# A change to a kernel

A Trainium2 kernel in Tile for eight cores. Each change is traced through the code before it is run; then its result is given, and at the end why.

## The inputs

From the reference program:

~~~python
D_MODEL = 1024
BATCH = 1
SEQ = 2048
DEPTH = 1
N_MIXERS = 4
EPS = 1e-6
CONV_WIDTH = 31
HGRN_EXPAND = 128
HGRN_HEADS = D_MODEL // HGRN_EXPAND
HGRN_CHUNK = 64
POOL_WINDOWS = (2, 4, 8, 16)
POOL_GROUPS = len(POOL_WINDOWS)
POOL_DIM = D_MODEL // POOL_GROUPS
SB_HEADS = 16
SB_HEAD_DIM = D_MODEL // SB_HEADS
SB_BLOCK = 128
MOE_GROUPS = 4
MOE_EXPERTS_PER_GROUP = 8
MOE_EXPERTS = MOE_GROUPS * MOE_EXPERTS_PER_GROUP
MOE_TOP_K = 2
MOE_HIDDEN = D_MODEL // 2
MOE_BLOCK = 128
kernel_name = "hybrid_interleaved_conv_hgrn2_pool_stickbreak_hmoe"
_drawn_inputs = setup_float32
def setup_float32(seed: int = 0) -> dict:
    key = jax.random.key(0)
    ks = iter(jax.random.split(key, 40))
    def nrm(shape, scale):
        return jax.random.normal(next(ks), shape, jnp.float32) * scale
    D = D_MODEL
    NA, NB, NC, ND = (_n_layers_of(m) for m in range(N_MIXERS))
    inv = D ** -0.5
    E, F = MOE_EXPERTS, MOE_HIDDEN
    return {
        "x": nrm((BATCH, SEQ, D), 1.0),
        "c": nrm((BATCH, D), 1.0),
        "ada_w": nrm((DEPTH, D, 6 * D), 0.5 * inv),
        "ada_b": nrm((DEPTH, 6 * D), 0.02),
        "norm_mix_g": 1.0 + nrm((DEPTH, D), 0.05),
        "norm_ffn_g": 1.0 + nrm((DEPTH, D), 0.05),
        "final_g": 1.0 + nrm((D,), 0.05),
        "conv_w_in": nrm((NA, D, 2 * D), inv),
        "conv_b_in": nrm((NA, 2 * D), 0.02),
        "conv_w_dw": nrm((NA, CONV_WIDTH, D), CONV_WIDTH ** -0.5),
        "conv_b_dw": nrm((NA, D), 0.02),
        "conv_ln_g": 1.0 + nrm((NA, D), 0.05),
        "conv_ln_b": nrm((NA, D), 0.02),
        "conv_w_out": nrm((NA, D, D), inv),
        "hgrn_w_in": nrm((NB, D, 4 * D), inv),
        "hgrn_lb_logits": nrm((DEPTH, D), 0.5),
        "hgrn_norm_g": 1.0 + nrm((NB, D), 0.05),
        "hgrn_w_out": nrm((NB, D, D), inv),
        "pool_w": nrm((NC, POOL_GROUPS, POOL_DIM, POOL_DIM), POOL_DIM ** -0.5),
        "pool_b": nrm((NC, D), 0.02),
        "pool_scale": 1.0 + nrm((NC, D), 0.1),
        "sb_w_qkv": nrm((ND, D, 3 * D), inv),
        "sb_w_out": nrm((ND, D, D), inv),
        "moe_w_rg": nrm((DEPTH, D, MOE_GROUPS), inv),
        "moe_b_rg": nrm((DEPTH, MOE_GROUPS), 0.01),
        "moe_w_re": nrm((DEPTH, D, E), inv),
        "moe_b_re": nrm((DEPTH, E), 0.01),
        "moe_w_gate": nrm((DEPTH, E, D, F), inv),
        "moe_w_up": nrm((DEPTH, E, D, F), inv),
        "moe_w_down": nrm((DEPTH, E, F, D), F ** -0.5),
    }
def setup_float32(seed=0):
    import zlib
    import numpy as np
    out = dict(_drawn_inputs(seed))
    spreads = {}
    factors = {'ada_b': 2.886,
     'norm_mix_g': 4.592,
     'norm_ffn_g': 3.051,
     'conv_b_in': 8.0,
     'conv_b_dw': 7.935,
     'conv_ln_g': 4.365,
     'conv_ln_b': 8.0,
     'moe_b_rg': 8.0,
     'moe_b_re': 8.0}
    for name, (base, spread) in spreads.items():
        noise = np.random.default_rng([zlib.crc32(name.encode()), seed]).standard_normal(out[name].shape)
        drawn = base * np.exp(spread * noise) if base else spread * noise
        out[name] = __import__('jax').numpy.asarray(drawn.astype(out[name].dtype))
    for name, factor in factors.items():
        out[name] = (out[name] * factor).astype(out[name].dtype)
    return out
def setup_inputs():
    return {k: jnp.asarray(v).astype(jnp.bfloat16) for k, v in setup_float32(0).items()}
~~~

## The kernel

This version passes the check below. Parts that the changes do not touch are left out, as marked.

~~~python
import numpy as np
from concourse import mybir
import concourse.bass as bass
from concourse.libnrt import PhysicalAddress, get_dma_mask_from_physical, logical_to_physical_core_id
BF = mybir.dt.bfloat16
F32 = mybir.dt.float32
F16 = mybir.dt.float16
I32 = mybir.dt.int32
U32 = mybir.dt.uint32
AX = ("core_a", "core_b", "hbm")
ALU = mybir.AluOpType
AF = mybir.ActivationFunctionType
GROUP = [list(range(8))]
EPS = 1e-6
NEG = -1e30
def input_shard_spec():
    return {"ada_w": (None, None, AX)}
def kernel(tc, ins, outs):
    nc = tc.nc
    out = outs[0]
    V, S, G, T = nc.vector, nc.scalar, nc.gpsimd, nc.tensor
    pid = nc.partition_id()
    tab = np.zeros((8, 128, 2), np.float32)
    for r in range(8):
        tab[r, :, 0] = r
        tab[r, :, 1] = 1.0 if r else 0.0
    tab_d = nc.inline_tensor(tab)
    id_d = nc.inline_tensor(np.eye(128, dtype=np.float32))
    tri_d = nc.inline_tensor(np.triu(np.ones((128, 128), np.float32), 1))
    hbuf = nc.dram_tensor("hbuf", [2048, 1024], BF)
    ybuf = nc.dram_tensor("ybuf", [2048, 1024], BF)
    rbuf = nc.dram_tensor("rbuf", [2048, 1024], BF)
    ubuf = nc.dram_tensor("ubuf", [1024, 292], F16)
    keep = tc.sbuf_pool(name="keep", bufs=1)
    kp = keep.__enter__()
    def kt(shape, dt, name):
        return kp.tile(shape, dt, name=name)
    pidt = kt([128, 2], F32, "pidt")
    id32 = kt([128, 128], F32, "id32")
    id16 = kt([128, 128], F16, "id16")
    idb = kt([128, 128], BF, "idb")
    tri16 = kt([128, 128], F16, "tri16")
    tri32 = kt([128, 128], F32, "tri32")
    ones32 = kt([128, 128], F32, "ones32")
    ones16 = kt([128, 128], F16, "ones16")
    onesb = kt([128, 128], BF, "onesb")
    nc.scalar.dma_start(out=id32[:], in_=id_d[:, :])
    V.tensor_copy(id16[:], id32[:])
    V.tensor_copy(idb[:], id32[:])
    V.memset(ones32[:], 1.0)
    V.memset(ones16[:], 1.0)
    V.memset(onesb[:], 1.0)
    tiny = kt([1, 8], F32, "tiny")
    V.memset(tiny[:], 0.0)
    S.activation(tiny[:], tiny[:], AF.Sigmoid)
    mhalf = kt([128, 4], F32, "mhalf")
    V.memset(mhalf[:], -0.5)
    def rsqrt(ap):
        G.tensor_tensor(ap, ap, mhalf[:, 0:ap.shape[-1]], ALU.pow)
    W = []
    for g in range(4):
        W.append([None, None, None])
    for g in range(2):
        W[g] = [kt([128, 8, 512], BF, f"wg{g}"), kt([128, 8, 512], BF, f"wu{g}"), kt([128, 4, 1024], BF, f"wd{g}")]
    wr = kt([128, 8, 36], BF, "wr")
    br = kt([1, 36], BF, "br")
    xo = kt([128, 2, 1024], BF, "xo")
    A2b = kt([128, 1024], F32, "A2b")
    B2b = kt([128, 1024], F32, "B2b")
    modT = kt([128, 48], F32, "modT")
    VT = kt([128, 128], F32, "VT")
    A2 = kt([128, 8], F32, "A2")
    wr32 = kt([128, 8, 36], F32, "wr32")
    wrA = kt([128, 8, 36], F32, "wrA")
    br32 = kt([1, 36], F32, "br32")
    browb = kt([128, 36], F32, "browb")
    SL = [kt([128, 512], F16, f"sl{i}") for i in range(2)]
    ysb = [kt([128, 1024], BF, f"ysb{i}") for i in range(6)]
    zz = kt([128, 512], BF, "zz")
    bcol = kt([128, 5, 8], F32, "bcol")
    bhi = kt([128, 5, 8], F16, "bhi")
# ... lines 82 to 84 left out
    wob = r1p.tile([128, 8, 1024], BF, name="wob")
    wo = wob[:].bitcast(F16)
    yT = r1p.tile([128, 8, 256], F16, name="yT")
    r2 = tc.sbuf_pool(name="r2", bufs=1, side="right")
    r2p = r2.__enter__()
    win = r2p.tile([128, 8, 2048], BF, name="win")
    hT = r2p.tile([128, 8, 289], F16, name="hT")
    U = r2p.tile([128, 8, 292], F16, name="U")
    U4 = r2p.tile([128, 8, 4, 284], F16, name="U4")
    wdT = r2p.tile([128, 8, 32], BF, name="wdT")
    wS = r2p.tile([128, 4, 8, 8], BF, name="wS")
    i4 = r2p.tile([128, 32], BF, name="i4")
    g1h = r2p.tile([128, 1024], F16, name="g1h")
    D = r2p.tile([128, 8, 4, 8, 32], BF, name="D")
# ... lines 99 to 102 left out
    ada = cp.tile([128, 8, 768], BF, name="ada")
    vrow = cp.tile([128, 128], BF, name="vrow")
    xh = cp.tile([32, 1024], BF, name="xh")
    wdr = cp.tile([31, 1024], BF, name="wdr")
# ... lines 107 to 114 left out
    def load_vec(n, q):
        ap = ins[n]
        src = ap[:] if len(ap.shape) == 1 else ap[0, :]
        cnt = dict(vecs)[n]
        q.dma_start(out=vrow[off[n]:off[n] + cnt, :], in_=src.rearrange("(k p) -> k p", p=128))
    crow = cp.tile([8, 128], BF, name="crow")
    hoff = ((pid + 7) % 8) * 256 + 224
    def load_ada(h):
        nc.sync.dma_start(out=ada[:, 4 * h:4 * h + 4, :],
                          in_=ins["ada_w"][0, 512 * h:512 * h + 512, :].rearrange("(k p) f -> p k f", p=128))
    nc.sync.dma_start(out=crow[:], in_=ins["c"][0, :].rearrange("(k p) -> k p", p=128))
    load_ada(0)
    nc.sync.dma_start(out=xo[:], in_=ins["x"][0, bass.ds(pid * 256, 256), :].rearrange("(i p) f -> p i f", p=128))
    nc.sync.dma_start(out=xh[:], in_=ins["x"][0, bass.ds(hoff, 32), :])
    load_ada(1)
    nc.scalar.dma_start(out=pidt[:], in_=tab_d[bass.ds(pid, 1), :, :].rearrange("a p c -> p (a c)"))
# ... lines 131 to 136 left out
    def load_win(c):
        for half in range(2):
            c0 = half * 1024 + c * 256
            nc.sync.dma_start(out=win[:, :, c0:c0 + 256], in_=w_in[:, c0:c0 + 256].rearrange("(k p) f -> p k f", p=128))
    load_win(0)
    def load_w(g, n):
        src = ins[("moe_w_gate", "moe_w_up", "moe_w_down")[n]]
        nc.sync.dma_start(out=W[g][n][:], in_=src[0, bass.ds(pid + g * 8, 1), :, :].rearrange("a (k p) f -> p (a k) f", p=128))
    def rowcast(halves, items):
        for n, dst in items:
            for h in range(2):
                for kk in range(4):
                    k = 4 * h + kk
                    for x, src in enumerate((bhi, blo)):
                        T.matmul(halves[h][:, kk * 128:(kk + 1) * 128], src[:, n, k:k + 1].to_broadcast([128, 128]), id16[:],
                                 start=(x == 0), stop=(x == 1))
                S.activation(dst[:, h * 512:(h + 1) * 512], halves[h], AF.Copy)
    with tc.psum_pool(name="psA", bufs=1) as pp:
        pm = pp.tile([128, 2, 512], F32, name="pm")
        pcv = pp.tile([128, 256], BF, name="pcv")
        T.transpose(pcv[:, 128:136], crow[:], idb[0:8, 0:8])
        cT = cp.tile([128, 8], F32, name="cT")
        V.tensor_copy(cT[:], pcv[:, 128:136])
        sg = cp.tile([128, 8], F32, name="csg")
        S.activation(sg[:], cT[:], AF.Sigmoid)
        cs = cp.tile([128, 8], F32, name="cs")
        V.tensor_tensor(cs[:], cT[:], sg[:], ALU.mult)
        chl = cp.tile([128, 8, 2], F16, name="chl")
# ... lines 165 to 171 left out
        mymod = cp.tile([128, 6], F32, name="mymod")
        V.tensor_reduce(mymod[:], pm[:, :, 0:12].rearrange("p h (t n) -> p t h n", n=2), mybir.AxisListType.XY, ALU.add)
        amod = cp.tile([128, 8, 6], F32, name="amod")
        V.tensor_copy(win[0:1, 0, 256:262], mymod[0:1, :])
        for c in range(1, 4):
            load_win(c)
        nc.sync.dma_start(out=wob[:], in_=ins["conv_w_out"][0].rearrange("(k p) f -> p k f", p=128))
        nc.sync.dma_start(out=wr[:, :, 0:4], in_=ins["moe_w_rg"][0].rearrange("(k p) f -> p k f", p=128))
        nc.sync.dma_start(out=wr[:, :, 4:36], in_=ins["moe_w_re"][0].rearrange("(k p) f -> p k f", p=128))
        nc.sync.dma_start(out=br[:, 0:4], in_=ins["moe_b_rg"][:, :])
        nc.sync.dma_start(out=br[:, 4:36], in_=ins["moe_b_re"][:, :])
        pw = pp.tile([128, 8, 32], BF, name="pwd")
        for k in range(8):
# ... lines 185 to 187 left out
        ss = cp.tile([128, 3], F32, name="ss")
        V.memset(ss[:], 1.0)
        jk = cp.tile([128, 1024], BF, name="jkp")
# ... lines 191 to 193 left out
        rs = cp.tile([128, 3], F32, name="rs")
        V.tensor_scalar(rs[:], ss[:], 1.0 / 1024, EPS, ALU.mult, ALU.add)
        rsqrt(rs[:])
        xs = cp.tile([128, 3, 1024], F16, name="xs")
        V.tensor_scalar(xs[:, 0, :], xo[:, 0, :], rs[:, 0:1], None, ALU.mult)
        S.activation(xs[:, 1, :], xo[:, 1, :], AF.Copy, scale=rs[:, 1:2])
        V.tensor_scalar(xs[0:32, 2, :], xh[:], rs[0:32, 2:3], None, ALU.mult)
        for t_ in [zz] + SL + ysb:
            tc.keep_in_program_order(V.memset(t_[:], 0.0))
        px = [pp.tile([128, 2, 512], F16, name=f"px{kk}") for kk in range(4)]
# ... lines 204 to 217 left out
        A1 = cp.tile([128, 8], F32, name="A1")
        V.scalar_tensor_tensor(A1[:], sc1, 1.0, VT[:, off["norm_mix_g"]:off["norm_mix_g"] + 8], ALU.add, ALU.mult)
        V.tensor_copy(hT[:, :, 288], sh1)
        for k in range(8):
            if k in (1, 4, 6):
                S.activation(hT[:, k, 0:288], px[k // 2][:, k % 2, 0:288], AF.Copy, scale=A1[:, k:k + 1])
            else:
                V.tensor_scalar(hT[:, k, 0:288], px[k // 2][:, k % 2, 0:288], A1[:, k:k + 1], None, ALU.mult)
        V.scalar_tensor_tensor(A2[:], sc2, 1.0, VT[:, off["norm_ffn_g"]:off["norm_ffn_g"] + 8], ALU.add, ALU.mult)
# ... lines 227 to 239 left out
        for k in range(8):
            (V if k in (0, 1, 3) else G).tensor_tensor(
                D[:, k], i4[:, None, None, :].to_broadcast([128, 4, 8, 32]), wS[:, :, k, :, None].to_broadcast([128, 4, 8, 32]), ALU.mult)
    r3.__exit__(None, None, None)
    r4 = tc.sbuf_pool(name="r4", bufs=1, side="right")
    r4p = r4.__enter__()
    y16 = r4p.tile([128, 8, 256], F16, name="y16")
    ysq = r4p.tile([128, 8, 256], BF, name="ysq")
    rl = r4p.tile([128, 2, 2, 128], F16, name="rl")
    st = r4p.tile([128, 4, 2], F32, name="st")
    z16 = r4p.tile([128, 128], F16, name="z16")
# ... lines 251 to 255 left out
    Y = [ppc.tile([128, 2, 256], F32, name=f"Y{i}") for i in range(4)]
# ... lines 257 to 260 left out
    def conv(u):
        for m_ in range(8):
            for i in range(4):
                T.matmul(units[u][32 * i:32 * i + 32, :], D[:, u, i, m_, :], U4[:, u, i, 4 * m_:4 * m_ + 256],
                         start=(m_ == 0), stop=(m_ == 7), tile_position=(0, 32 * i))
        V.tensor_scalar(y16[:, u, :], units[u], bdw[:, u:u + 1], None, ALU.add)
        S.activation(ysq[:, u, :], units[u], AF.Square, bias=bdw[:, u:u + 1])
    with tc.psum_pool(name="psB", bufs=2) as pp:
        for ct in range(8):
            pa = pp.tile([128, 289], F32, name="pa")
            pg = pp.tile([128, 289], F32, name="pg")
# ... lines 272 to 274 left out
            bb = wk2.tile([128, 2], F32, name="bb")
            V.tensor_tensor(bb[:, 1:2], pg[:, 288:289], bin_[:, 8 + ct:9 + ct], ALU.add)
            sgt = wk2.tile([128, 288], F32, name="sgt")
# ... lines 278 to 280 left out
            V.tensor_scalar(U[:, ct, 0:32], U[:, ct, 0:32], pidt[:, 1:2], None, ALU.mult)
            nc.sync.dma_start(out=ubuf[ct * 128:ct * 128 + 128, :], in_=U[:, ct, :])
            if ct in (1, 3, 5, 6, 7):
                c0 = ct - 1 if ct < 6 else ct
                for s_ in range(4):
                    q = G if ct < 6 else (nc.sync, nc.scalar)[s_ % 2]
                    q.dma_start(out=U4[32 * s_:32 * s_ + 32, c0:ct + 1, :, :].rearrange("c k i x -> c (k i) x"),
                                      in_=ubuf[c0 * 128:ct * 128 + 128, s_ + 2:s_ + 286].rearrange("(k c) x -> c k x", c=32))
# ... lines 289 to 295 left out
    V.tensor_copy(W[0][0][0:1, 0, 0:8], U4[0:1, 7, 0, 0:8])
    tc.keep_in_program_order(V.memset(zz[0:1, 0:8], 0.0))
    for n in range(8):
        nc.sync.dma_start(out=ybuf[256 * n:256 * n + 256, :].rearrange("(p c) (h f) -> p (c h) f", p=128, h=2),
                          in_=zz[:, None, :].to_broadcast([128, 4, 512]))
    for g, n in ((0, 0), (0, 1), (0, 2), (1, 0), (1, 1)):
        load_w(g, n)
    with tc.psum_pool(name="psD", bufs=1) as pp:
        pst = pp.tile([128, 4], F32, name="pst")
        plt = pp.tile([128, 2, 2, 128], F32, name="pln")
        RC = [pp.tile([128, 512], F32, name=f"rc{i}") for i in range(2)]
        T.matmul(pst[:], z16[:], ones16[:, 0:4], start=True, stop=False)
        def stats(u):
            for t in range(2):
                for x, (src, one) in enumerate(((y16, ones16), (ysq, onesb))):
                    T.matmul(pst[:, 2 * x + t:2 * x + t + 1], src[:, u, t * 128:(t + 1) * 128], one[:, 0:1], start=False,
                             stop=(u == 7 and x == 1 and t == 1))
# ... lines 313 to 318 left out
        tc.keep_in_program_order(V.tensor_copy(br32[:], br[:]))
        tc.keep_in_program_order(V.tensor_tensor(wrA[:], wr32[:], A2[:, :, None].to_broadcast([128, 8, 36]), ALU.mult))
        T.matmul(RC[0][:, 0:36], ones32[0:1, :], br32[:], start=True, stop=False)
        for k in range(8):
            T.matmul(RC[0][:, 0:36], bcol[:, 2, k:k + 1].to_broadcast([128, 128]), wr32[:, k, :], start=False, stop=(k == 7))
        tc.keep_in_program_order(V.tensor_copy(browb[:], RC[0][:, 0:36]))
        for u in range(6, 8):
# ... lines 326 to 337 left out
        for t in range(2):
            dl = wk2.tile([128, 2, 128], F32, name="dl")
# ... lines 340 to 345 left out
        for t in range(2):
            c = slice(128 * t, 128 * t + 128)
            zc = wk2.tile([128, 8, 128], F16, name="zc")
            tc.keep_in_program_order(V.tensor_tensor(zc[:], y16[:, :, c], rl[:, t, 0:1, :].to_broadcast([128, 8, 128]), ALU.mult))
            tc.keep_in_program_order(V.tensor_tensor(zc[:], zc[:], rl[:, t, 1:2, :].to_broadcast([128, 8, 128]), ALU.add))
            for u in range(8):
                S.activation(yT[:, u, c], zc[:, u, :], AF.Silu, scale=lng[:, u:u + 1], bias=lnb[:, u:u + 1])
# ... lines 353 to 358 left out
    x2 = lp.tile([128, 2, 1024], F32, name="x2")
    hi = lp.tile([128, 2, 1024], BF, name="hi")
    for g in range(2, 4):
        W[g] = [lp.tile([128, 8, 512], BF, name=f"wg{g}"), lp.tile([128, 8, 512], BF, name=f"wu{g}"), lp.tile([128, 4, 1024], BF, name=f"wd{g}")]
# ... lines 363 to 372 left out
    g2h, fgb = lp.tile([128, 1024], F16, name="g2h"), A2b
    junk2 = wk.tile([128, 1024], BF, name="junk2")
    gp = wk.tile([128, 2, 8], F32, name="gp")
    V.memset(gp[:], NEG)
    V.memset(route[:], 0.0)
    with tc.psum_pool(name="psE", bufs=1) as pp, \
            tc.collective(replica_groups=GROUP, shared_outs=[hbuf[:, :], aroute[:]], sems=2) as cc:
        po = [[pp.tile([128, 512], F32, name=f"po{i}{n}") for n in range(2)] for i in range(2)]
        s2s = [wk.tile([128, 1], F32, name="s2") for _ in range(2)]
        def normed(i):
            h2 = wk.tile([128, 1024], F32, name="h2")
            for n in range(2):
                c = slice(n * 512, (n + 1) * 512)
                tc.keep_in_program_order(V.scalar_tensor_tensor(h2[:, c], po[i][n][:], s2s[i][:], A2b[:, c], ALU.mult, ALU.mult))
                tc.keep_in_program_order(V.tensor_tensor(hi[:, i, c], h2[:, c], B2b[:, c], ALU.add))
        def spread(i, q):
            cc.remote_dma_broadcast_einops(hbuf[:, :].rearrange("(x R p) f -> x p R f", R=8, p=64)[2 * i + q], hi[64 * q:64 * q + 64, i, :],
                                           remote_sem=cc.sems[0], repeat="R p f -> S p R f")
# ... lines 391 to 396 left out
        hlT = [wk.tile([128, 8, 128], F32, name="hlT") for _ in range(2)]
        plx = pp.tile([128, 72], F32, name="pl")
        pl = [plx[:, 36 * i:36 * i + 36] for i in range(2)]
        for i in range(2):
            sq = wk.tile([128, 2], F32, name="sq")
            V.tensor_copy(x2[:, i, 0:512], po[i][0][:])
            S.activation(junk2[:, 0:512], po[i][0][:], AF.Square, accum_out=sq[:, 0:1])
            S.activation(x2[:, i, 512:1024], po[i][1][:], AF.Copy)
            S.activation(junk2[:, 0:512], po[i][1][:], AF.Square, accum_out=sq[:, 1:2])
            s2 = s2s[i]
            V.tensor_tensor(s2[:], sq[:, 0:1], sq[:, 1:2], ALU.add)
            V.tensor_scalar(s2[:], s2[:], 1.0 / 1024, EPS, ALU.mult, ALU.add)
            rsqrt(s2[:])
            for n in range(2):
                pt = pp.tile([128, 4, 128], F32, name=f"pt{(2 * i + n) % 3}")
                for k in range(4):
                    T.transpose(pt[:, k, :], x2[:, i, (4 * n + k) * 128:(4 * n + k + 1) * 128], id32[:])
                if n:
                    V.tensor_copy(hlT[i][:, 4:8], pt[:])
                else:
                    S.activation(hlT[i][:, 0:4], pt[:], AF.Copy)
            if i == 0:
                normed(0)
                spread(0, 0)
            for k in range(8):
                T.matmul(pl[i], hlT[i][:, k, :], wrA[:, k, :], start=(k == 0), stop=(k == 7))
        L = wk.tile([128, 2, 36], F32, name="L")
        for i in range(2):
            V.scalar_tensor_tensor(L[:, i, :], pl[i], s2s[i][:], browb[:], ALU.mult, ALU.add)
        V.tensor_copy(gp[:, :, 0:4], L[:, :, 0:4])
        gm = wk.tile([128, 2, 8], F32, name="gm")
        gi = wk.tile([128, 2, 8], U32, name="gi")
        for i in range(2):
            V.max(gm[:, i, :], gp[:, i, :])
        for i in range(2):
            V.max_index(gi[:, i, :], gm[:, i, :], gp[:, i, :])
        V.tensor_copy(route[:, :, 0], gi[:, :, 0])
        oh = wk.tile([128, 2, 4], F32, name="oh")
        V.tensor_tensor(oh[:], iota4[:, None, 0:4].to_broadcast([128, 2, 4]), route[:, :, 0:1].to_broadcast([128, 2, 4]), ALU.is_equal)
        ing4 = wk.tile([128, 2, 4, 8], F32, name="ing4")
        V.tensor_tensor(ing4[:], L[:, :, 4:36].rearrange("p i (g e) -> p i g e", g=4), oh[:, :, :, None].to_broadcast([128, 2, 4, 8]), ALU.mult)
        ing = wk.tile([128, 2, 8], F32, name="ing")
        V.tensor_reduce(ing[:], ing4[:].rearrange("p i g e -> p i e g"), mybir.AxisListType.X, ALU.add)
        v8 = wk.tile([128, 2, 8], F32, name="v8")
        i8 = wk.tile([128, 2, 8], U32, name="i8")
        for i in range(2):
            V.max(v8[:, i, :], ing[:, i, :])
        for i in range(2):
            V.max_index(i8[:, i, :], v8[:, i, :], ing[:, i, :])
        V.tensor_copy(route[:, :, 1:3], i8[:, :, 0:2])
        cc.remote_dma_broadcast_einops(aroute[:].rearrange("p r i f -> p r (i f)"), route[:].rearrange("p i f -> p (i f)"),
                                       remote_sem=cc.sems[1], repeat="R p f -> S p R f")
        tc.keep_in_program_order(V.tensor_copy(hi[64:128, 0, 0:2], hi[64:128, 0, 0:2]))
        spread(0, 1)
        normed(1)
        for q in range(2):
            spread(1, q)
        for n, dst in ((3, g2h), (4, fgb)):
            for h in range(2):
                pt = pp.tile([128, 4, 128], F32, name=f"pt{(2 * n + h) % 3}")
                for kk in range(4):
                    for x, src in enumerate((bhi, blo)):
                        tc.keep_in_program_order(T.matmul(
                            pt[:, kk, :], src[:, n, 4 * h + kk:4 * h + kk + 1].to_broadcast([128, 128]), id16[:],
                            start=(x == 0), stop=(x == 1)))
                tc.keep_in_program_order(S.activation(dst[:, h * 512:(h + 1) * 512], pt[:].rearrange("p a b -> p (a b)"), AF.Copy))
        tc.keep_in_program_order(V.tensor_tensor(dd[:, :, 0:4], gp[:, :, 0:4], gm[:, :, 0:1].to_broadcast([128, 2, 4]), ALU.subtract))
        V.tensor_tensor(dd[:, :, 4], v8[:, :, 0], v8[:, :, 1], ALU.subtract)
        V.tensor_tensor(dd[:, :, 5], v8[:, :, 1], v8[:, :, 0], ALU.subtract)
        S.activation(sp[:], dd[:], AF.Tanh, scale=0.5)
        cc.wait_inc(cc.sems[1], 16, acquire=[aroute[:]])
        cc.wait_inc(cc.sems[0], 64, acquire=[hbuf[:, :]])
    wpool.__exit__(None, None, None)
    r1.__exit__(None, None, None)
    mpool = tc.sbuf_pool(name="moe", bufs=1)
    mp = mpool.__enter__()
    xg = mp.tile([128, 12, 1024], BF, name="xg")
    xsT = [mp.tile([128, 8, 512], BF, name=f"xsT{i}") for i in range(2)]
    hid = [mp.tile([128, 4, 512], BF, name=f"hid{i}") for i in range(2)]
    psG = tc.psum_pool(name="psG", bufs=1)
    psg = psG.__enter__()
    PG = [psg.tile([128, 512], F32, name=f"pgt{i}") for i in range(2)]
    PU = [psg.tile([128, 512], F32, name=f"put{i}") for i in range(2)]
    PD = [psg.tile([128, 512], F32, name=f"pdt{i}") for i in range(2)]
    S.activation(hid[0][0:1, 0, 0:8], zz[0:1, 0:8], AF.Silu)
    io128 = kt([128, 128], F32, "io128")
    G.iota(io128[:], [[1, 128]], base=0, channel_multiplier=0, allow_small_or_imprecise_dtypes=True)
    io16 = kt([128, 128], F16, "io16")
    V.tensor_copy(io16[:], io128[:])
    tok1 = kt([128, 16], F32, "tok1")
    G.iota(tok1[:], [[64, 8], [1024, 2]], base=1, channel_multiplier=1, allow_small_or_imprecise_dtypes=True)
    G.tensor_scalar(tok1[64:128, :], tok1[64:128, :], 448.0, None, ALU.add)
    gofs = kt([128, 16, 4], F32, "gofs")
    G.iota(gofs[:], [[0, 16], [512, 4]], base=1, channel_multiplier=0, allow_small_or_imprecise_dtypes=True)
    cofs = kt([1, 4, 4], F32, "cofs")
    G.iota(cofs[:], [[0, 4], [128, 4]], base=0, channel_multiplier=0, allow_small_or_imprecise_dtypes=True)
    rt = aroute[:].rearrange("p r i f -> p (r i) f")
    m = kt([128, 17, 4], F16, "m")
    V.memset(m[:], 0.0)
    pos = kt([128, 16, 4], F32, "pos")
    tot = kt([1, 4], F32, "tot")
    cnt = kt([1, 4, 4], I32, "cnt")
    flag = kt([1, 2], I32, "flag")
    qofs = kt([128, 16], F32, "qofs")
    G.iota(qofs[:], [[128, 8], [0, 2]], base=1, channel_multiplier=0, allow_small_or_imprecise_dtypes=True)
    q1 = kt([128, 16], F32, "q1")
    mf = kt([128, 16, 4], F16, "mf")
    gidx = kt([128, 16], I32, "gidx")
    sidx = kt([128, 16], I32, "sidx")
    ipool = tc.sbuf_pool(name="idx", bufs=1)
    ip = ipool.__enter__()
    it = {}
    def itile(shape, dt, name):
        if name not in it:
            it[name] = ip.tile(shape, dt, name=name)
        return it[name]
    def positions(ps):
        mine = itile([128, 16], F16, "mine")
        m2 = itile([128, 16], F16, "m2")
        V.tensor_scalar(mine[:], rt[:, :, 1], pidt[:, 0:1], None, ALU.is_equal)
        V.tensor_scalar(m2[:], rt[:, :, 2], pidt[:, 0:1], None, ALU.is_equal)
        V.tensor_tensor(mine[:], mine[:], m2[:], ALU.add)
        V.tensor_tensor(mf[:], iota4[:, None, 0:4].to_broadcast([128, 16, 4]), rt[:, :, 0:1].to_broadcast([128, 16, 4]), ALU.is_equal)
        V.tensor_tensor(m[:, 0:16, :], mf[:], mine[:, :, None].to_broadcast([128, 16, 4]), ALU.mult)
        pc = ps[:, 0:68].rearrange("p (j g) -> p j g", g=4)
        T.matmul(pc, tri16[:], m[:], start=True, stop=False)
        for j in range(16):
            T.matmul(pc[:, j + 1:17, :], ones16[:], m[:, j:j + 1, :].to_broadcast([128, 16 - j, 4]), start=False, stop=(j == 15))
        V.tensor_copy(pos[:], pc[:, 0:16, :])
        S.activation(tot[:], pc[0:1, 16, :], AF.Copy)
        pq = ps[:, 68:84]
        T.matmul(pq, tri16[:], mine[:], start=True, stop=False)
        T.matmul(pq[:, 1:16:2], ones16[:], mine[:, 0:16:2], start=False, stop=True)
    def sendrows(ps):
        pq = ps[:, 68:84]
        qs = itile([128, 16], F32, "qs")
        V.tensor_tensor(q1[:], pq, qofs[:], ALU.add)
        V.tensor_scalar(qs[:], pq, 128.0, 896.0, ALU.is_ge, ALU.mult)
        V.tensor_tensor(q1[:], q1[:], qs[:], ALU.add)
    def counts():
        eq = itile([128, 2, 2, 8], F32, "eq")
        tc.keep_in_program_order(V.tensor_tensor(eq[:], iota4[:, None, None, :].to_broadcast([128, 2, 2, 8]), route[:, :, 1:3, None].to_broadcast([128, 2, 2, 8]),
                        ALU.is_equal))
        ind = itile([128, 2, 8], F16, "ind")
        V.tensor_tensor(ind[:], eq[:, :, 0, :], eq[:, :, 1, :], ALU.add)
        i8 = itile([128, 16, 8], F16, "i8")
        i9 = itile([128, 16, 8], F16, "i9")
        for t_, f in ((i8, 1), (i9, 2)):
            tc.keep_in_program_order(V.tensor_tensor(
                t_[:], iota4[:, None, :].to_broadcast([128, 16, 8]), rt[:, :, f:f + 1].to_broadcast([128, 16, 8]), ALU.is_equal))
        V.tensor_tensor(i8[:], i8[:], i9[:], ALU.add)
        pe = itile([128, 16, 4, 8], F16, "pe")
        V.tensor_tensor(pe[:], mf[:, :, :, None].to_broadcast([128, 16, 4, 8]), i8[:, :, None, :].to_broadcast([128, 16, 4, 8]), ALU.mult)
        sn = itile([128, 2, 4], F32, "sn")
        tc.keep_in_program_order(V.tensor_scalar(sn[:], sp[:, :, 0:4], -1.0, 1.0, ALU.mult, ALU.add))
        V.tensor_scalar(sp[:], sp[:], 1.0, None, ALU.add)
# ... lines 553 to 560 left out
    def flags(pe, eq, ind):
        pr = PD[0][:, 0:16].rearrange("p (i c) -> p i c", i=2)
        T.matmul(pr, tri16[:], ind[:], start=True, stop=False)
        T.matmul(pr[:, 1, :], ones16[:], ind[:, 0, :], start=False, stop=True)
        V.tensor_tensor(eq[:], eq[:], pr[:, :, None, :].to_broadcast([128, 2, 2, 8]), ALU.mult)
        rp = itile([128, 2, 2], F32, "rp")
        V.tensor_reduce(rp[:], eq[:], mybir.AxisListType.X, ALU.add)
        rq = itile([128, 2, 2], F32, "rq")
        V.tensor_scalar(rq[:], rp[:], 128.0, 896.0, ALU.is_ge, ALU.mult)
        V.scalar_tensor_tensor(rp[:], route[:, :, 1:3], 128.0, rp[:], ALU.mult, ALU.add)
        V.tensor_tensor(rq[:], rq[:], rp[:], ALU.add)
        V.tensor_copy(ri[:], rq[:])
        pn = PD[1][0:1, 0:256]
        for i in range(2):
            T.matmul(pn.rearrange("p (d x) -> p d x", d=8), ones16[:, 0:1],
                     pe[:].rearrange("p (d i) g c -> p d i (g c)", i=2)[:, :, i, :], start=(i == 0), stop=(i == 1))
        ce = itile([1, 32], F32, "ce")
        cp = itile([1, 64], F32, "cp")
        V.tensor_reduce(ce[:], pn.rearrange("p (d x) -> p x d", d=8), mybir.AxisListType.X, ALU.add)
        V.tensor_reduce(cp[:].rearrange("p (d c) -> p d c", d=8), pn.rearrange("p (d g c) -> p d c g", d=8, g=4), mybir.AxisListType.X, ALU.add)
        fl = itile([1, 2], F32, "fl")
        V.tensor_reduce(fl[:, 0:1], ce[:], mybir.AxisListType.X, ALU.max)
        V.tensor_reduce(fl[:, 1:2], cp[:], mybir.AxisListType.X, ALU.max)
        V.tensor_scalar(fl[:, 0:1], fl[:, 0:1], 512.0, None, ALU.is_gt)
        V.tensor_scalar(fl[:, 1:2], fl[:, 1:2], 128.0, None, ALU.is_gt)
        V.tensor_copy(flag[:], fl[:])
    def build(r, pp):
        mm = itile([128, 16, 4], F32, "mm")
        V.scalar_tensor_tensor(mm[:], pos[:], 512.0 * (r + 1), m[:, 0:16, :], ALU.is_lt, ALU.mult)
        if r:
            V.scalar_tensor_tensor(mm[:], pos[:], 512.0 * r, mm[:], ALU.is_ge, ALU.mult)
        tt = itile([128, 16, 4], F32, "tt")
        V.scalar_tensor_tensor(tt[:], pos[:], -512.0 * r, gofs[:], ALU.add, ALU.add)
        V.tensor_tensor(tt[:], tt[:], mm[:], ALU.mult)
        slot = itile([128, 16], F32, "slot")
        V.tensor_reduce(slot[:], tt[:], mybir.AxisListType.X, ALU.add)
        sloti = itile([128, 16], I32, "sloti")
        V.tensor_scalar(sloti[:], slot[:], -1.0, None, ALU.add)
        hi7 = itile([128, 16], I32, "hi7")
        V.tensor_scalar(hi7[:], sloti[:], 7, None, ALU.logical_shift_right)
        lo7 = itile([128, 16], I32, "lo7")
        V.tensor_scalar(lo7[:], sloti[:], 127, None, ALU.bitwise_and)
        lo7f = itile([128, 16], F32, "lo7f")
        V.tensor_copy(lo7f[:], lo7[:])
        lo7h = itile([128, 16], F16, "lo7h")
        V.tensor_copy(lo7h[:], lo7[:])
        oB = itile([128, 16, 16], F16, "oB")
        V.tensor_tensor(oB[:], io128[:, None, 0:16].to_broadcast([128, 16, 16]), hi7[:, :, None].to_broadcast([128, 16, 16]), ALU.is_equal)
        oBt = itile([128, 16, 2, 16], F16, "oBt")
        oA = itile([128, 16, 128], F16, "oA")
        for j in range(13, 16):
            G.tensor_scalar(oA[:, j, :], io16[:], lo7f[:, j:j + 1], None, ALU.is_equal)
        for x, (v_, eng) in enumerate(((tok1, V), (q1, G))):
            eng.tensor_tensor(oBt[:, :, x, :], oB[:], v_[:, :, None].to_broadcast([128, 16, 16]), ALU.mult)
        for j in (slice(0, 7), slice(7, 13)):
            w = j.stop - j.start
            V.tensor_tensor(oA[:, j, :], io16[:, None, :].to_broadcast([128, w, 128]), lo7h[:, j, None].to_broadcast([128, w, 128]), ALU.is_equal)
        cf = itile([1, 4, 4], F32, "cf")
        tr_ = itile([1, 4], F32, "totr")
        tc.keep_in_program_order(V.tensor_scalar(tr_[:], tot[:], -512.0 * r, None, ALU.add))
        V.tensor_tensor(cf[:], tr_[:, :, None].to_broadcast([1, 4, 4]), cofs[:], ALU.is_gt)
        V.tensor_scalar(cf[:], cf[:], 127.0, 1.0, ALU.mult, ALU.add)
        V.tensor_scalar(cf[:, :, 0], tr_[:], 1.0, 512.0, ALU.max, ALU.min)
        V.tensor_copy(cnt[:], cf[:])
        pi = pp.tile([128, 2, 16], F32, name="pi")
        for j in range(16):
            T.matmul(pi[:], oA[:, j, :], oBt[:, j], start=(j == 0), stop=(j == 15))
        V.tensor_scalar(gidx[:], pi[:, 0, :], -1.0, 0.0, ALU.add, ALU.max)
        V.tensor_scalar(sidx[:], pi[:, 1, :], -1.0, None, ALU.add)
    ENG = ((T, mybir.EngineType.PE), (S, mybir.EngineType.Activation), (V, mybir.EngineType.DVE))
    def chunk(c):
        G.indirect_dma_start(xg[:, c % 12, :], None, hbuf[:, :], bass.IndirectOffsetOnAxis(ap=gidx[:, c:c + 1], axis=0))
    def widths(engs, gs=range(4)):
        for eng, et in engs:
            for g in gs:
                _, ns = nc.values_load_multi_w_load_instructions(cnt[0:1, g, :], engines=(et,), min_val=1, max_val=512,
                                                                  skip_runtime_bounds_check_because="clamped to 1..512 where computed")
                reg = eng.shape_register
                eng.move_shape([reg(4 * g + c) for c in range(4)], [[(1, ns[0])]] + [[(1, n), (128, 4)] for n in ns[1:]])
                if eng is T:
                    eng.move_shape([reg(16 + 3 * g + c) for c in range(3)], [[(1, n)] for n in ns[1:]])
                elif eng is V:
                    eng.move_shape([reg(16 + 2 * g + x) for x in range(2)], [[(1, ns[2]), (w, 8)] for w in (128, 512)])
                else:
                    eng.move_shape([reg(16 + 4 * g + x) for x in range(4)],
                                   [[(1, n), (w, 8)] for n in (ns[1], ns[3]) for w in (128, 512)])
    def fold(g, eng, ks):
        for k in ks:
            tc.keep_in_program_order(eng.tensor_tensor(W[g][2][:, k, 512:1024], W[g][2][:, k, 512:1024], g2h[:, 512:1024], ALU.mult))
    def experts(pt, key, first=False):
        sh = lambda ap, eng, i: ap.shape_from_register(eng.shape_register(i))
        ycount = [0]
        pts = [pt_[:] for pt_ in pt] + [pd[:].bitcast(BF).rearrange("p (k m) -> p k m", k=8) for pd in PD]
        def trans(g, c):
            p_ = pts[c % (2 if g else 4)]
            f = (lambda ap: sh(ap, T, 15 + 3 * g + c)) if c else (lambda ap: ap)
            for k in range(8):
                T.matmul(f(p_[:, k, :]), xg[:, (4 * g + c) % 12, k * 128:(k + 1) * 128], f(idb[:]), start=True, stop=True, is_transpose=True)
            dst = xsT[g % 2][:, :, c * 128:(c + 1) * 128]
            if c % 2:
                S.activation(sh(dst, S, 17 + 4 * g + c - 1), sh(p_, S, 16 + 4 * g + c - 1), AF.Copy)
            elif c:
                V.tensor_copy(sh(dst, V, 17 + 2 * g), sh(p_, V, 16 + 2 * g))
            else:
                V.tensor_copy(dst, p_)
        def gate_up(g, hook=None):
            for mt in range(4):
                pg, pu, sl = PG[mt % 2], PU[mt % 2], SL[mt % 2]
                for ps, w in ((pg, W[g][0]), (pu, W[g][1])):
                    for k in range(8):
                        T.matmul(sh(ps[:], T, 4 * g), w[:, k, mt * 128:(mt + 1) * 128], sh(xsT[g % 2][:, k, :], T, 4 * g),
                                 start=(k == 0), stop=(k == 7))
                S.activation(sh(sl[:], S, 4 * g), sh(pg[:], S, 4 * g), AF.Silu)
                V.tensor_tensor(hid[g % 2][:, mt, :], pu[:], sl[:], ALU.mult)
                if hook and mt == 1:
                    hook()
        def down(g, c):
            f = (lambda ap, eng: sh(ap, eng, 4 * g + c)) if c else (lambda ap, eng: ap)
            y = ysb[ycount[0] % 6]
            pd = (PD, (PG[0], PU[0]))[c % 2]
            ycount[0] += 1
            for h in range(2):
                for mt in range(4):
                    T.matmul(f(pd[h][:], T), hid[g % 2][:, mt, c * 128:(c + 1) * 128], f(W[g][2][:, mt, h * 512:(h + 1) * 512], T),
                             start=(mt == 0), stop=(mt == 3))
                if h:
                    S.activation(f(y[:, 512:1024], S), f(pd[h][:], S), AF.Copy)
                else:
                    V.tensor_tensor(y[:, 0:512], pd[h][:], g2h[:, 0:512], ALU.mult)
            sc = G.indirect_dma_start(ybuf[:, :], bass.IndirectOffsetOnAxis(ap=sidx[:, 4 * g + c:4 * g + c + 1], axis=0), y[:], None,
                                      bounds_check=2047, oob_is_err=False)
            tc.declare_no_dep(sc.ins, group=key, reason="distinct rows")
            tc.add_to_no_dep_group(key, sc.ins)
        for c in range(4):
            trans(0, c)
        for c in range(12, 16):
            chunk(c)
        if first:
            fold(1, G, range(4))
            cs = counts()
        gate_up(0, (lambda: flags(*cs)) if first else None)
        for g in range(4):
            for todo in ((trans, 0), (trans, 1), (down, 3), (down, 2), (trans, 2), (down, 1), (trans, 3), (down, 0)):
                if todo[0] is down:
                    down(g, todo[1])
                elif g < 3:
                    trans(g + 1, todo[1])
            if first and not g:
                tc.keep_in_program_order(G.tensor_copy(W[3][0][0:1, 0, 0:8], zz[0:1, 0:8]))
                for n in range(3):
                    load_w(3, n)
            if first and g < 2:
                fold(g + 2, G, range(4))
            if g < 3:
                gate_up(g + 1)
    with tc.psum_pool(name="psF", bufs=1) as pp:
        ps = pp.tile([128, 512], F32, name="ps")
        positions(ps)
        sendrows(ps)
        build(0, pp)
        for c in range(12):
            chunk(c)
        for g, n in ((1, 2), (2, 0)):
            G.tensor_copy(W[g][n][0:1, 0, 0:8], xg[0:1, 11, 0:8])
        for g, n in ((1, 2), (2, 0), (2, 1), (2, 2)):
            load_w(g, n)
        fold(0, V, range(4))
        widths(ENG[1:])
        for g in range(4):
            widths(ENG[:1], (g,))
            for t_ in ((PG + PU)[2 * (g % 2):2 * (g % 2) + 2], (PD[g % 2],))[0] + ([PD[g]] if g < 2 else []):
                tc.keep_in_program_order(T.matmul(t_[:], zz[:, 0:128], zz[:], start=True, stop=True))
    with tc.psum_pool(name="psH", bufs=1) as pp:
        experts([pp.tile([128, 8, 128], BF, name=f"ptx{i}") for i in range(2)], "sc0", True)
    over = nc.values_load(flag[0:1, 0:1], min_val=0, max_val=1)
    with tc.If(over > 0):
        for r in range(1, 4):
            with tc.psum_pool(name=f"psF{r}", bufs=1) as pp:
                build(r, pp)
                for c in range(12):
                    chunk(c)
                widths(ENG)
            with tc.psum_pool(name=f"psH{r}", bufs=1) as pp:
                experts([pp.tile([128, 8, 128], BF, name=f"ptx{r}{i}") for i in range(2)], f"sc{r}")
    ipool.__exit__(None, None, None)
    psG.__exit__(None, None, None)
    mpool.__exit__(None, None, None)
    with tc.sbuf_pool(name="fin", bufs=1, side="right") as fp, tc.psum_pool(name="psZ", bufs=1) as pp:
        dw = fp.tile([128, 2, 2, 128], F16, name="dw")
        for i in range(2):
            for n in range(2):
                V.tensor_scalar(dw[:, i, n, :], id16[:], wgt[:, i, n:n + 1], None, ALU.mult)
        orecv = fp.tile([128, 8, 2, 1024], BF, name="orecv")
        yy = [[fp.tile([128, 1024], BF, name=f"y{i}{n}") for n in range(2)] for i in range(2)]
        oo = [fp.tile([128, 1024], BF, name=f"oo{i}") for i in range(2)]
        with tc.collective(replica_groups=GROUP, shared_outs=[rbuf[:, :], orecv[:]], sems=6) as cc:
            def back(h):
                r_ = slice(1024 * h, 1024 * h + 1024)
                cc.remote_dma_broadcast_einops(rbuf[r_, :].rearrange("(R t) f -> R t f", R=8), ybuf[r_, :], remote_sem=cc.sems[h],
                                               rearrange="R (S t) f -> S R t f")
            back(0)
            more = nc.values_load(flag[0:1, 1:2], min_val=0, max_val=1)
            with tc.If(more > 0):
# ... lines 764 to 769 left out
            P = tc.keep_in_program_order
            P(cc.rebase())
            for i in range(2):
                acc = fp.tile([128, 1024], F32, name=f"acc{i}")
                accf = acc
                jk = fp.tile([128, 1024], BF, name="jk")
                s3 = fp.tile([128, 3], F32, name=f"s3{i}")
                hs = [slice(0, 512), slice(512, 1024)]
                for h, c in enumerate(hs):
                    pf = pp.tile([128, 512], F32, name=f"pf{i}{h}")
# ... lines 780 to 791 left out
                for arm in tc.SwitchCoreId([mybir.EngineType.Pool, mybir.EngineType.SP], n=128):
# ... lines 793 to 797 left out
                    for h, c in enumerate(hs):
# ... lines 799 to 801 left out
                        if rank:
                            cc.remote_dma(orecv[:, rank, i, c], oo[i][:, c], remote_sem=sem, pid=pas[0].pnc,
                                          routing_id=pas[0].rid, dma_engine_mask=masks[rank])
                        else:
                            if not h:
                                if i:
                                    G.tensor_scalar(oo[i][:, hs[1]], accf[:, hs[1]], s3[:, 2:3], None, ALU.mult)
                                nc.sync.dma_start(out=dst[:, 0, :], in_=oo[i][:])
                            cc.wait_inc(sem, sum(bin(k).count("1") for k in masks[1:]), acquire=[orecv[:, :, i, c]])
                            nc.sync.dma_start(out=dst[:, 1:8, c], in_=orecv[:, 1:8, i, c])
    late.__exit__(None, None, None)
    keep.__exit__(None, None, None)
~~~

## The check

Each version is built for the chip and then run in the instruction-level simulator with its race detector on. The run must end, and the outputs must be finite and agree with the reference within bounds. A version can fail by a data race, a semaphore race, a deadlock, NaN or inf, wrong values, a read of memory that it has not written, or a refusal by the build. The simulator fills memory that was never written with NaN and refuses most reads of bytes that still belong to an earlier tile. Tile gives a tile its slot at its first write; tiles of one tag take their slots in the order in which the code first writes them, while other ready work may be reordered; a deadlock over slots is found when the kernel is built.

## Change 1, to the kernel above

~~~diff
--- before.py
+++ after.py
@@ -1,5 +1,6 @@
 import numpy as np
 from concourse import mybir
+from concourse.dve_ops import TENSOR_MUL_SAT
 import concourse.bass as bass
 from concourse.libnrt import PhysicalAddress, get_dma_mask_from_physical, logical_to_physical_core_id
 BF = mybir.dt.bfloat16
@@ -475,6 +476,8 @@
     hid = [mp.tile([128, 4, 512], BF, name=f"hid{i}") for i in range(2)]
     psG = tc.psum_pool(name="psG", bufs=1)
     psg = psG.__enter__()
+    for h_ in hid:
+        nc.sync.dma_start(out=h_[:], in_=zz[:, None, :].to_broadcast([128, 4, 512]))
     PG = [psg.tile([128, 512], F32, name=f"pgt{i}") for i in range(2)]
     PU = [psg.tile([128, 512], F32, name=f"put{i}") for i in range(2)]
     PD = [psg.tile([128, 512], F32, name=f"pdt{i}") for i in range(2)]
@@ -636,7 +639,7 @@
                 _, ns = nc.values_load_multi_w_load_instructions(cnt[0:1, g, :], engines=(et,), min_val=1, max_val=512,
                                                                   skip_runtime_bounds_check_because="clamped to 1..512 where computed")
                 reg = eng.shape_register
-                eng.move_shape([reg(4 * g + c) for c in range(4)], [[(1, ns[0])]] + [[(1, n), (128, 4)] for n in ns[1:]])
+                eng.move_shape([reg(4 * g + c) for c in range(4)], [[(1, ns[0])]] + [[(1, n * 4)] if eng is V else [(1, n), (128, 4)] for n in ns[1:]])
                 if eng is T:
                     eng.move_shape([reg(16 + 3 * g + c) for c in range(3)], [[(1, n)] for n in ns[1:]])
                 elif eng is V:
@@ -650,6 +653,7 @@
     def experts(pt, key, first=False):
         sh = lambda ap, eng, i: ap.shape_from_register(eng.shape_register(i))
         ycount = [0]
+        mul = lambda out, a, b: V.custom_op(TENSOR_MUL_SAT, out=out, in0=a, in1=b, s0=3.4e38, s1=-3.4e38)
         pts = [pt_[:] for pt_ in pt] + [pd[:].bitcast(BF).rearrange("p (k m) -> p k m", k=8) for pd in PD]
         def trans(g, c):
             p_ = pts[c % (2 if g else 4)]
@@ -671,7 +675,7 @@
                         T.matmul(sh(ps[:], T, 4 * g), w[:, k, mt * 128:(mt + 1) * 128], sh(xsT[g % 2][:, k, :], T, 4 * g),
                                  start=(k == 0), stop=(k == 7))
                 S.activation(sh(sl[:], S, 4 * g), sh(pg[:], S, 4 * g), AF.Silu)
-                V.tensor_tensor(hid[g % 2][:, mt, :], pu[:], sl[:], ALU.mult)
+                mul(sh(hid[g % 2][:, mt, :], V, 4 * g), sh(pu[:], V, 4 * g), sh(sl[:], V, 4 * g))
                 if hook and mt == 1:
                     hook()
         def down(g, c):
@@ -686,7 +690,7 @@
                 if h:
                     S.activation(f(y[:, 512:1024], S), f(pd[h][:], S), AF.Copy)
                 else:
-                    V.tensor_tensor(y[:, 0:512], pd[h][:], g2h[:, 0:512], ALU.mult)
+                    mul(f(y[:, 0:512], V), f(pd[h][:], V), f(g2h[:, 0:512], V))
             sc = G.indirect_dma_start(ybuf[:, :], bass.IndirectOffsetOnAxis(ap=sidx[:, 4 * g + c:4 * g + c + 1], axis=0), y[:], None,
                                       bounds_check=2047, oob_is_err=False)
             tc.declare_no_dep(sc.ins, group=key, reason="distinct rows")
~~~

### Trace

1. The diff, in order.
 - Import: a new name, `TENSOR_MUL_SAT`.
 - After `psg`: two `nc.sync` DMAs fill `hid[0]` and `hid[1]` ([128,4,512] BF) from `zz`.
 - `widths`: Vector registers 4g+1..4g+3 become `[(1, n * 4)]` instead of `[(1, n), (128, 4)]`; PE and Activation keep theirs.
 - `experts`: `mul` wraps the custom op with s0=3.4e38, s1=-3.4e38.
 - `gate_up`: the `hid` product is cut to Vector register 4g.
 - `down`: the `y[:, 0:512]` product is cut to register 4g+c for c>0 and stays full at c=0.

2. Fill. Is `zz` written, and is the shape right? `V.memset(t_[:], 0.0)` over `[zz] + SL + ysb` wrote it, and the `ybuf` DMA already uses `zz[:, None, :].to_broadcast([128, 4, 512])`. Both sides are BF, so there is no cast and the sync queue is legal by the Trainium skill's DMA page. The next writer, `S.activation(hid[0][0:1, 0, 0:8], ...)`, overlaps in a tracked tile, so Tile orders it behind the DMA. It writes Silu(0)=0. `hid` itself takes the room of `wpool` and `r1`; the DMA only waits for their release, and the sync DMAs printed after it (`load_w(1, 2)` and so on) supply nothing that this release needs.

3. Registers. Do the Vector numbers collide? g=0 uses 0..3 and g=3 uses 12..15; the `trans` pair uses 16+2g+x, 16..23. They are disjoint. Register 4g+c had no Vector reader in the printed old code, so reshaping it disturbs nobody. `widths(ENG[1:])` runs over all g before `experts`, and `widths(ENG)` precedes each later round.

4. Is `n * 4` a sound count? `cf` gives ns[0]=clamp(tot,1,512) and for c≥1 either 1 or 128. So register 4g+c holds 4 or 512. With 128: elements 0..511, the same set as (1,128),(128,4). The declared bound of 512 on n would allow 2048, but the old form with n=512 also reaches element 895 of a 512 row, so a static bound on that product was not applied there; the values reached at run time are at most 512. The value is an expression lowered to register arithmetic.

5. `gate_up`, first trip g=0, mt=0, tot say 130: PE writes PG[0] and PU[0] columns 0..129, Activation writes `sl` 0..129, Vector reads `pu` and `sl` 0..129 and writes `hid[0][:,0,0:130]`. All use ns[0] of the same g. Then `down(0,1)` loads `hid[0][:, mt, 128:256]`, where 130..255 are unwritten by the product. Would that be NaN? The new fill covers all four mt rows of both tiles, so they are zero. At g=2, `hid[0]` may hold group 0's values in that tail: finite. These columns become output partitions of unused slots only, as M of the matmul; they do not mix with other tokens. For such slots `pi` is 0 and `sidx` is -1, and `bounds_check=2047, oob_is_err=False` drops the row. The same holds for c=0 when tot<128.

6. `down` with n=1, for instance tot=100, c=3. PE writes columns 0,128,256,384 of its bank; Vector now reads columns 0..3. Columns 1..3 are not of this product. Is that an unwritten read? The banks PD, PG[0], PU[0] are initialised over all 512 columns by `T.matmul(t_[:], zz[:, 0:128], zz[:], ...)`: g=0 covers PG[0], PG[1], PD[0]; g=1 covers PU[0], PU[1], PD[1]. `first_mm` clears bits, not data, per the PSUM page, and the old `pd[h][:]` read took all 512 columns. Chunk c=3 has no token when n=1, so every row is dropped. `y` beyond 4 columns was zeroed with `ysb`, or holds earlier results; nothing unwritten leaves.

7. A middle trip, g=1, c=2, n=128: `down` takes PD, full 512 columns on PE, Vector and Activation. Last trip, g=3, c=0: `f` is the identity, full width, register-free. Both give the old result.

8. Operand legality. in0 is F32 PSUM, in1 F16 SBUF, output BF SBUF: a single PSUM input, satisfying the one-PSUM-input rule for VectorE. Output and inputs share one register, so element counts match; the skill's rule that a DVE program must write exactly what dst promises is kept at 4, ns[0] or 512.

9. The custom op's meaning. Is it clamp(in0*in1, s1, s0)? The name and the two limits suggest upper s0, lower s1; its body is not printed and the Trainium skill does not say. With ±3.4e38, under the fp32 maximum, ordinary products pass untouched. If the limits were reversed, every value would be wrong; nothing printed points that way.

10. Order. Vector's trimmed reads touch the same tiles as before, so PE's reuse of PU and PD still waits on them. No semaphore is written by hand.

11. Weighing: the riskiest new access is the stationary read of `hid` columns past ns[0], closed by the `zz` fill; next is columns 1..3 of the bank at n=1, closed by the zero matmuls and the dropped rows. What remains is the custom op's acceptance of register shapes by the builder. The forecast is a pass.

Verdict before the run: it passes the check (chance of passing: 80 in 100).

### Result

The version passed the check.

## Why change 1 passed

A near version read memory that it had not written, or went out of bounds:

~~~text
concourse.bass_interp.WorkerFailure: Worker process crashed during simulation: 1 (exit code 1), 2 (exit code 1), 4 (exit code 1), 5 (exit code 1), 6 (exit code 1), 7 (exit code 1), 8 (exit code 1)
Worker 1 raised RuntimeError: Attempt to read data for sbuf tensor hid0_1346 (id: 136) accessed memory that's potentially conflicting with
- ysq_413 (line 248, id: 75)
(The other workers' errors are in this exception's `raised`, and on stderr.)
~~~

From that version to this one:

~~~diff
--- before.py
+++ after.py
@@ -477,4 +477,6 @@
     psG = tc.psum_pool(name="psG", bufs=1)
     psg = psG.__enter__()
+    for h_ in hid:
+        nc.sync.dma_start(out=h_[:], in_=zz[:, None, :].to_broadcast([128, 4, 512]))
     PG = [psg.tile([128, 512], F32, name=f"pgt{i}") for i in range(2)]
     PU = [psg.tile([128, 512], F32, name=f"put{i}") for i in range(2)]
@@ -638,5 +640,5 @@
                                                                   skip_runtime_bounds_check_because="clamped to 1..512 where computed")
                 reg = eng.shape_register
-                eng.move_shape([reg(4 * g + c) for c in range(4)], [[(1, ns[0])]] + [[(1, n), (128, 4)] for n in ns[1:]])
+                eng.move_shape([reg(4 * g + c) for c in range(4)], [[(1, ns[0])]] + [[(1, n * 4)] if eng is V else [(1, n), (128, 4)] for n in ns[1:]])
                 if eng is T:
                     eng.move_shape([reg(16 + 3 * g + c) for c in range(3)], [[(1, n)] for n in ns[1:]])
~~~

The change could most easily have broken at the stationary read in `down`. The product in `gate_up` now writes `hid[g % 2][:, mt, :]` only up to `ns[0]`, while `down` still loads all 128 columns of each chunk, `hid[g % 2][:, mt, c * 128:(c + 1) * 128]`. Where a group has fewer than 512 tokens, the tail comes from whatever the tile held before. The added loop `for h_ in hid:` fills both tiles completely from the zeroed `zz`. In the first round groups 0 and 1 therefore read zeros there; groups 2 and 3, and every group of a later round, read zeros or earlier products. Those columns become rows of empty slots, whose `sidx` is -1, and `bounds_check=2047, oob_is_err=False` drops them.

The near version lacks that loop. Its run stopped on a read of `hid0_1346` that still belonged to `ysq_413`. The message does not name the reading instruction; in the printed code only the stationary load in `down` reads `hid`. The deciding rule is the check's own: most reads of bytes that still belong to an earlier tile are refused.

The near version also kept `[(1, n), (128, 4)]` for the Vector registers. The message points to nothing there: the product into `hid` uses register `4 * g`, whose shape `[(1, ns[0])]` is the same in both versions. No run of the fill without that edit is shown. In the kernel before the change, `V.tensor_tensor(hid[g % 2][:, mt, :], pu[:], sl[:], ALU.mult)` wrote all 512 columns, so no tail stayed unwritten.

On a chip. No chip run of this version is shown, and a pass in the simulator leaves that open.

The trace in hindsight. The forecast was right. Step 5 decided it: it asked what lies past `ns[0]` in `hid` and closed it with the fill, which the near version's message confirms. No step that the forecast rests on is false.

Step 2's "takes the room of `wpool` and `r1`" rests on left-out allocation lines; the message shows that bytes of `hid0` had been `ysq`'s, a tile of `r4p`, so that step's list of pools is at best incomplete. Step 9 guessed the body of `TENSOR_MUL_SAT` from its name and limits. The pass settles in the simulator that the builder takes the op with register shapes, and that its values agree within bounds.

To carry over. When a write is cut to a run-time width while a later read keeps the full width, find who writes the remaining columns first, and check that the fill covers every buffer of the rotation.
